# A change to a kernel

A Trainium2 kernel in raw Bass. Each change is traced through the code before it is run; then its result is given, and at the end why.

## The inputs

From the reference program:

~~~python
D_MODEL = 1024
BATCH = 1
SEQ = 1024
DEPTH = 1
BRANCH_WIDTH = D_MODEL // 2
N_BRANCHES = 3
GM_CHUNK = 128
GM_GROUPS = 8
GM_GROUP_DIM = BRANCH_WIDTH // GM_GROUPS
DN_HEADS = 4
DN_HEAD_DIM = BRANCH_WIDTH // DN_HEADS
DN_CHUNK = 64
CONV_WIDTH = 4
SB_HEADS = 8
SB_HEAD_DIM = BRANCH_WIDTH // SB_HEADS
SB_BLOCK = 128
D_FF = 4 * D_MODEL
NORM_EPS = 1e-6
PROJ_SIZES = (BRANCH_WIDTH, BRANCH_WIDTH, BRANCH_WIDTH, BRANCH_WIDTH, BRANCH_WIDTH, BRANCH_WIDTH, DN_HEADS, DN_HEADS, BRANCH_WIDTH, BRANCH_WIDTH, BRANCH_WIDTH, N_BRANCHES * D_MODEL)
P_IN = 9 * BRANCH_WIDTH + 2 * DN_HEADS + N_BRANCHES * D_MODEL
kernel_name = "hybrid_gated_gmlp_deltanet_stickbreaking"
_drawn_inputs = setup_inputs
def setup_inputs(seed: int = 0) -> dict:
    key = jax.random.key(seed)
    ks = jax.random.split(key, 16)
    f32 = jnp.float32
    nrm = lambda k, shp: jax.random.normal(k, shp, f32)
    x = nrm(ks[0], (BATCH, SEQ, D_MODEL))
    norm_g = 1.0 + 0.05 * nrm(ks[1], (DEPTH, 4, D_MODEL))
    w_in = nrm(ks[2], (DEPTH, D_MODEL, P_IN)) * D_MODEL ** -0.5
    b_in = 0.01 * nrm(ks[3], (DEPTH, P_IN))
    sgu_ln_g = 1.0 + 0.05 * nrm(ks[4], (DEPTH, BRANCH_WIDTH))
    sgu_ln_b = 0.01 * nrm(ks[5], (DEPTH, BRANCH_WIDTH))
    w_spatial = nrm(ks[6], (DEPTH, GM_GROUPS, GM_CHUNK, GM_CHUNK)) * GM_CHUNK ** -0.5
    b_spatial = 1.0 + 0.05 * nrm(ks[7], (DEPTH, GM_GROUPS, GM_CHUNK))
    conv_w = nrm(ks[8], (DEPTH, CONV_WIDTH, 3 * BRANCH_WIDTH)) * CONV_WIDTH ** -0.5
    a_log = jnp.log(jax.random.uniform(ks[9], (DEPTH, DN_HEADS), f32, 1.0, 16.0))
    dt = jnp.exp(jax.random.uniform(ks[10], (DEPTH, DN_HEADS), f32, float(np.log(1e-3)), float(np.log(1e-1))))
    dt_bias = dt + jnp.log(-jnp.expm1(-dt))
    dn_norm_g = 1.0 + 0.05 * nrm(ks[11], (DEPTH, DN_HEAD_DIM))
    w_branch = nrm(ks[12], (DEPTH, N_BRANCHES, BRANCH_WIDTH, D_MODEL)) * BRANCH_WIDTH ** -0.5
    w_out = nrm(ks[13], (DEPTH, D_MODEL, D_MODEL)) * D_MODEL ** -0.5
    w_ff1 = nrm(ks[14], (DEPTH, D_MODEL, D_FF)) * D_MODEL ** -0.5
    w_ff2 = nrm(ks[15], (DEPTH, D_FF, D_MODEL)) * D_FF ** -0.5
    return {"x": x, "norm_g": norm_g, "w_in": w_in, "b_in": b_in,
            "sgu_ln_g": sgu_ln_g, "sgu_ln_b": sgu_ln_b, "w_spatial": w_spatial, "b_spatial": b_spatial,
            "conv_w": conv_w, "a_log": a_log, "dt_bias": dt_bias, "dn_norm_g": dn_norm_g,
            "w_branch": w_branch, "w_out": w_out, "w_ff1": w_ff1, "w_ff2": w_ff2}
def setup_inputs(seed=0):
    import zlib
    import numpy as np
    out = dict(_drawn_inputs(seed))
    spreads = {}
    factors = {'b_in': 4.605, 'sgu_ln_g': 4.056, 'sgu_ln_b': 8.0, 'b_spatial': 2.834, 'dn_norm_g': 2.815}
    for name, (base, spread) in spreads.items():
        noise = np.random.default_rng([zlib.crc32(name.encode()), seed]).standard_normal(out[name].shape)
        drawn = base * np.exp(spread * noise) if base else spread * noise
        out[name] = jnp.asarray(drawn.astype(out[name].dtype))
    for name, factor in factors.items():
        out[name] = (out[name] * factor).astype(out[name].dtype)
    return out
~~~

## The kernel

This version passes the check below. Parts that the changes do not touch are left out, as marked.

~~~python
import concourse.bass as bass
from concourse import mybir
from contextlib import ExitStack
import numpy as np
P = 128
D = 1024
S = 1024
KT = D // P
HALF = 512
BW = 512
EPS = 1e-6
NCH = S // P
# ... lines 13 to 18 left out
PAIR_FF = 40
# ... lines 20 to 23 left out
ROW_GATE01 = 28
# ... lines 25 to 31 stand in the diff
V_BIN = V_NORM + 32
# ... lines 33 to 42 left out
def hybrid_decoder_layer(nc, xT, w_stream, w_bd, w_spT, cols_in, consts_in, outT):
# ... lines 44 to 47 left out
    yT = nc.dram_tensor("branch_outputs", (12, P, S), f32, kind="Internal").ap()
    x1T = nc.dram_tensor("residual", (KT, P, S), f32, kind="Internal").ap()
    top = ExitStack()
    scope = [top]
    def sb(name, shape, dt=f32):
        return scope[0].enter_context(nc.sbuf_tensor(name, shape, dt))
    def sem(name):
        return top.enter_context(nc.semaphore(name))
# ... lines 56 to 62 stand in the diff
        w_hi = [sb(f"w_hi{s}", [P, KT, P], f32r) for s in range(2)]
        w_lo = [sb(f"w_lo{s}", [P, KT, P], f32r) for s in range(2)]
        act_hi = sb("act_hi", [P, KT, S], f32r)
        act_lo = sb("act_lo", [P, KT, S], f32r)
# ... lines 67 to 74 left out
        scope[0] = ExitStack()
# ... lines 76 to 84 stand in the diff
            bd = sb("bd", [P, NCH, 8])
# ... lines 86 to 106 left out
        d_X, d_B, d_r = d_gB, d_bB, d_eg
        d_o = d_cv[2]
        scope[0] = ExitStack()
        with scope[0]:
# ... lines 111 to 119 left out
            a_from = sb("a_from", [P, P], f32r)
            a_ones = sb("a_ones", [P, P], f32r)
# ... lines 122 to 127 left out
        with scope[0]:
            g_w = sb("g_w", [P, 8, P])
            g_v = sb("g_v", [P, 4, S])
            g_u = sb("g_u", [P, 4, S])
            g_sq = [sb(f"g_sq{s}", [P, HALF]) for s in range(2)]
# ... lines 133 to 139 left out
        with scope[0]:
            y_hi = sb("y_hi", [P, 12, S], f32r)
            y_lo = sb("y_lo", [P, 12, S], f32r)
# ... lines 143 to 145 left out
        outer = ExitStack()
# ... lines 147 to 165 stand in the diff
        g_bank = [bank("gemm0"), bank("gemm1")]
        z_bank = [bank("z0"), bank("z1")]
        c_bank = bank("cumsum")
# ... lines 169 to 174 stand in the diff
        lo_ready = [sem(f"lo_ready{s}") for s in range(2)]
        blk_done = [sem(f"blk_done{s}") for s in range(2)]
        half_ready = sem("half_ready")
        bank_read = [sem(f"bank_read{s}") for s in range(2)]
        stored = [sem(f"stored{s}") for s in range(2)]
# ... lines 180 to 188 stand in the diff
        use = [sem(f"use{s}") for s in range(2)]
        small = sem("small")
        bd_mm, wbd_zero, bdT_ready = sem("bd_mm"), sem("wbd_zero"), sem("bdT_ready")
        w_sq, w_added = sem("w_sq"), sem("w_added")
# ... lines 193 to 207 left out
        pad_zero = sem("pad_zero")
# ... lines 209 to 223 stand in the diff
            eng.sem_inc(apart, 1)
# ... lines 225 to 230 stand in the diff
            sp.dma_start(w_raw[s][:], w_stream[n, s]).then_inc(raw_loaded[s], 16)
        def split_hi(act, n, s, first=False):
# ... lines 233 to 235 left out
            nc.scalar.activation(w_hi[s][:], w_raw[s][:].rearrange("p (k c) -> p k c", k=KT), ACT.Copy).then_inc(hi_ready[s], 1)
        def split_lo(dve, n, s):
            dve.wait_ge(hi_ready[s], n + 1)
            nc.vector.tensor_tensor(w_lo[s][:], w_raw[s][:].rearrange("p (k c) -> p k c", k=KT),
                                    w_hi[s][:].bitcast(f32), ALU.subtract).then_inc(lo_ready[s], 1)
# ... lines 241 to 249 left out
        def product_half(pe, n, s, hf, a_hi, a_lo, fills, ready=None):
            pe.wait_ge(bank_read[hf], 1 + fills)
            for k in range(KT):
                if ready is not None and hf == 0:
                    pe.wait_ge(*ready(k))
                product_step(pe, n, s, hf, k, a_hi, a_lo)
# ... lines 256 to 280 left out
        def pe_block(pe, n, s, a_hi, a_lo, extra):
            for hf in range(2):
                product_half(pe, n, s, hf, a_hi, a_lo, 2 * n + s + extra)
        MIX_BRANCH = 12
# ... lines 285 to 296 left out
        def pe_beside(pe, b):
            for step in b.steps():
# ... lines 299 to 301 left out
                if k == 0:
                    pe.wait_ge(bank_read[hf], 1 + 2 * n + s)
# ... lines 304 to 315 left out
        def dve_beside(dve, b):
            for step in b.steps():
# ... lines 318 to 362 stand in the diff
                nc.scalar.activation(out[:, HALF * hf:HALF * hf + HALF], d_bank[hf][:], ACT.Ln, scale=scale, bias=eps).then_inc(ln_ready, 1)
            act.wait_ge(ln_ready, 2 * i + 2)
            nc.scalar.activation(out[:], out[:], ACT.Exp, scale=-0.5).then_inc(rstd_ready, 1)
# ... lines 366 to 386 left out
        DN_FUNCS = (ACT.Identity, ACT.Identity, ACT.Gelu)
# ... lines 388 to 393 stand in the diff
            for r in range(4):
                sp.dma_start(x_sb[:, 2 * r:2 * r + 2, :], xT[2 * r:2 * r + 2].rearrange("k p s -> p k s")).then_inc(x_in[r], 16)
            sp.dma_start(cols[:], cols_in).then_inc(loaded, 16)
            sp.dma_start(consts[:], consts_in).then_inc(loaded, 16)
            sp.dma_start(wbd[:], w_bd).then_inc(loaded, 16)
# ... lines 399 to 440 left out
            for r in range(2):
                sp.dma_start(g_v[:, 2 * r:2 * r + 2, :], pT[ROW_V[r]:ROW_V[r] + 2].rearrange("k p s -> p k s")).then_inc(g_load, 16)
# ... lines 443 to 445 left out
            for b in range(8):
                sp_block(sp, PAIR_SG + b // 2, b % 2)
                if b >= 4:
                    sp.wait_ge(g_out, b - 3)
                    sp.dma_start(yT[b - 4], g_y[b % 2][:]).then_inc(g_store[b % 2], 16)
            for s in range(2):
                sp.wait_ge(g_store[s], 32)
# ... lines 453 to 460 stand in the diff
                    load_weights(sp, n + 1, s)
                    for r in range(4):
# ... lines 463 to 465 left out
                        sp.wait_ge(bank_read[hf], 1 + 2 * PAIR_BR + 12 * i + 2 * q + dd)
                        sp.dma_start(gate[r % 2][:], pT[row, :, HALF * hf:HALF * hf + HALF]).then_inc(gate_ld[r % 2], 16)
            end_phase(sp, 5)
            with sp.Fori(0, 4) as i:
                for s in range(2):
# ... lines 471 to 480 stand in the diff
            with sp.Fori(PAIR_FF, N_PAIRS - 1) as n:
# ... lines 482 to 506 stand in the diff
            act.wait_ge(small, 3)
# ... lines 508 to 512 left out
            for h in range(4):
                last = nc.scalar.activation(bt[3][:, h, :], cols[:, V_ALOG + h:V_ALOG + h + 1].broadcast_to([P, NCH]), ACT.Exp)
            last.then_inc(small, 1)
            act_block(act, N_SB - 1, 0, ACT.Identity)
            act.wait_ge(small, 12)
# ... lines 518 to 524 stand in the diff
            with act.Fori(0, 4) as i:
                b = Beside(PAIR_AT + 2 * i, AT_SLOTS, (ACT.Identity,) * 2)
                act_beside(act, b)
                for hf in range(2):
                    act.wait_ge(at_vt, 2 * i + hf + 1)
                    src = z_bank[hf][:].rearrange("p (n c) -> p n c", c=P)
# ... lines 531 to 535 left out
                def copy_z(x):
# ... lines 537 to 539 left out
                    nc.scalar.activation(a_z[x % 4][:, cols_of(x)], z_bank[x % 2][:, cols_of(x)], ACT.Copy, scale=0.125).then_inc(z_read, 1)
# ... lines 541 to 647 left out
            for b in range(4):
                for hf in range(2):
# ... lines 650 to 653 left out
                    nc.scalar.activation(g_sq[x % 2][:], g_v[:, b, HALF * hf:HALF * hf + HALF], ACT.Square).then_inc(g_act, 1)
                    act_beside(act, b8)
            act.wait_ge(g_pe, 10)
            for hf in range(2):
                nc.scalar.activation(g_rstd[:, HALF * hf:HALF * hf + HALF], d_bank[hf][:], ACT.Ln, scale=1.0 / BW, bias=eps).then_inc(g_chain, 1)
# ... lines 659 to 661 left out
            for b in range(4):
                for hf in range(2):
                    act.wait_ge(g_pe, 10 + 4 * b + hf + 1)
                    if b:
                        act.wait_ge(g_pe, 10 + 4 * b)
                    nc.scalar.activation(g_vt[:, 4 * hf:4 * hf + 4, :], z_bank[hf][:].rearrange("p (n c) -> p n c", c=P), ACT.Copy).then_inc(g_act, 1)
                act_beside(act, b8)
# ... lines 669 to 675 stand in the diff
                    n, s = PAIR_BR + 3 * i + q // 2, q % 2
# ... lines 677 to 681 left out
                    if q % 3 == 2:
                        for dd in range(2):
# ... lines 684 to 686 left out
                            nc.scalar.activation(tile_of(act_hi, d), m_acc[:, dd, :], ACT.Copy).then_inc(mh_ready, 1)
            end_phase(act, 5)
            exp_ln_tables()
            with act.Fori(0, 4) as i:
                for s in range(2):
                    n = PAIR_OUT + i
                    for hf in range(2):
                        wait_half(act, n, s, hf, 2 * n + s + HALF_BRANCH)
                        settle(act)
                        nc.scalar.activation(tile_of(mixed, 2 * i + s)[:, HALF * hf:HALF * hf + HALF], g_bank[hf][:], ACT.Copy).then_inc(bank_read[hf], 1)
                    split_hi(act, n + 1, s)
                    act.wait_ge(w_added, 2 * i + s + 1)
                    for hf in range(2):
                        act.wait_ge(bank_read[hf], 1 + 2 * n + s + 1 + MIX_BRANCH)
# ... lines 701 to 711 stand in the diff
                settle(act)
                nc.scalar.activation(tile_of(f_hi, blk)[:, HALF * hf:HALF * hf + HALF], f_t[hf][:], ACT.Copy).then_inc(f_hr, 1)
            def ff_group(g, last=False):
                with act.Fori(0, 4) as i:
                    for s in range(2):
                        n = PAIR_FF + 8 * g + i
                        for hf in range(2):
                            c = 16 * g + 4 * i + 2 * s + hf
                            wait_half(act, n, s, hf, 2 * n + s + HALF_BRANCH)
                            act.wait_ge(f_lr, 1 + 16 * g + 4 * i + 2 * s)
# ... lines 722 to 742 stand in the diff
                    pe_block(pe, i, s, act_hi, act_lo, 0)
            pe.wait_ge(small, 2)
            for hf in range(2):
                t = slice(HALF * hf, HALF * hf + HALF)
                for k in range(KT):
                    nc.tensor.matmul(z_bank[hf][:], wbd_parts[:, k, :], act_hi[:, k, t], start=(k == 0), stop=False)
                    last = nc.tensor.matmul(z_bank[hf][:], wbd_parts[:, k, :], act_lo[:, k, t], start=False, stop=(k == KT - 1))
# ... lines 750 to 753 left out
            for n in range(NCH):
                for part in range(2):
                    last = nc.tensor.matmul(c_bank[:, 8 * n:8 * n + 8], bdT[:, P * n:P * n + P], ident[0:16, 8 * part:8 * part + 8],
                                            start=(part == 0), stop=(part == 1))
            last.then_inc(bd_mm, 1)
            pe_block(pe, N_SB - 1, 0, act_hi, act_lo, 0)
# ... lines 760 to 766 stand in the diff
                pe_beside(pe, b)
                pe.wait_ge(at_loaded, 64 * i + 64)
                for hf in range(2):
                    for n in range(4):
                        last = nc.tensor.transpose(z_bank[hf][:, P * n:P * n + P], a_vT[:, P * (4 * hf + n):P * (4 * hf + n) + P], ident)
# ... lines 772 to 808 left out
                for x in range(NST + LAG):
# ... lines 810 to 812 left out
                    if 1 <= x < NST + 1:
# ... lines 814 to 820 stand in the diff
                    pe_beside(pe, b)
# ... lines 822 to 825 left out
                for j, sq in enumerate((d_eg, d_dt)):
# ... lines 827 to 833 stand in the diff
                    for g in range(2):
# ... lines 835 to 869 left out
                for n in range(NCH):
# ... lines 871 to 875 left out
                    nc.tensor.matmul(d_bank[0][:, 0:P], d_TT[:, n, :], d_vb[:, n, :], start=True, stop=False)
                    nc.tensor.matmul(d_bank[0][:, 0:P], d_wt[:, n, :], d_S[:], start=False, stop=True).then_inc(dn_scan_mm, 1)
# ... lines 878 to 880 left out
                    nc.tensor.matmul(d_bank[0][:, P:2 * P], d_kt[:, n, :], d_vn[:], start=True, stop=True).then_inc(dn_scan_mm, 1)
                    beside()
# ... lines 883 to 905 stand in the diff
            for b in range(4):
                pe.wait_ge(g_chain, 13 + 4 * b + 2)
                for hf in range(2):
# ... lines 909 to 913 left out
                    last.then_inc(g_pe, 1)
                pe_beside(pe, b8)
                pe.wait_ge(g_act, 8 + 2 * b + 2)
                for hf in range(2):
                    if b:
                        pe.wait_ge(g_out, b)
                    for m in range(4):
                        for e in range(2):
                            last = nc.tensor.matmul(d_bank[hf][64 * e:64 * e + 64, P * m:P * m + P],
# ... lines 923 to 955 stand in the diff
                    for s in range(2):
# ... lines 957 to 967 stand in the diff
            dve.wait_ge(small, 1)
            nc.vector.tensor_tensor(wbd_parts[:, :, 8:16], wbd[:], wbd_parts[:, :, 0:8].bitcast(f32), ALU.subtract).then_inc(small, 1)
            dve.wait_ge(rstd_ready, 1)
            normalised(dve, 0, x_sb, V_NORM, rstd0, hbuf)
# ... lines 972 to 980 left out
            nc.vector.tensor_tensor(bd[:], c_bank[:, 0:64].rearrange("p (n c) -> p n c", c=8),
                                    cols[:, None, V_BBD:V_BBD + 8].broadcast_to([P, NCH, 8]), ALU.add).then_inc(small, 1)
# ... lines 983 to 1177 left out
            with dve.Fori(0, 2) as i:
                for q in range(6):
                    n, s = PAIR_BR + 3 * i + q // 2, q % 2
                    for r in range(4):
                        dd, hf = divmod(r, 2)
                        acc = m_acc[:, dd, HALF * hf:HALF * hf + HALF]
# ... lines 1184 to 1190 left out
                        added = 16 * i + 8 * (q // 3) + 4 * (q % 3 - 1) + r
                        if first:
                            dve.wait_ge(ml_ready, 1 + 4 * i + 2 * (q // 3))
                        else:
                            dve.wait_ge(m_added, added)
                        nc.vector.tensor_tensor(acc if first else m_t[:], g_bank[hf][:], gate[hf][:], ALU.mult).then_inc(bank_read[hf], 1)
                        if not first:
                            dve.wait_ge(bank_read[hf], 1 + 2 * PAIR_BR + uses + 1)
                            nc.vector.tensor_tensor(acc, acc, m_t[:], ALU.add).then_inc(m_added, 1)
                    split_lo(dve, n + 1, s)
                    if q % 3 == 2:
                        for dd in range(2):
                            d = 4 * i + 2 * (q // 3) + dd
# ... lines 1204 to 1224 stand in the diff
            def ff_group(g, first=False, last=False):
                with dve.Fori(0, 4) as i:
                    for s in range(2):
                        n = PAIR_FF + 8 * g + i
                        for hf in range(2):
                            c = 16 * g + 4 * i + 2 * s + hf
                            t = slice(HALF * hf, HALF * hf + HALF)
                            dve.wait_ge(bank_read[hf], 1 + 2 * n + s + 1 + MIX_BRANCH)
                            nc.vector.tensor_tensor(f_t[hf][:], f_t[hf][:], f_t[hf][:], ALU.mult).then_inc(f_sqr, 1)
                            dve.wait_ge(f_hr, c + 1)
                            nc.vector.tensor_tensor(tile_of(f_lo, 2 * i + s)[:, t], f_t[hf][:], tile_of(f_hi, 2 * i + s)[:, t].bitcast(f32),
                                                    ALU.subtract).then_inc(f_lr, 1)
                        split_lo(dve, n + 1, s)
                def add_pair(i, split):
                    for s in range(2):
                        n = PAIR_FF + 8 * g + 4 + i
                        for hf in range(2):
                            acc = tile_of(mixed, 2 * i + s)[:, HALF * hf:HALF * hf + HALF]
                            wait_half(dve, n, s, hf, 2 * n + s + HALF_BRANCH)
                            if first:
                                nc.vector.tensor_copy(acc, g_bank[hf][:]).then_inc(bank_read[hf], 1)
                            else:
# ... lines 1247 to 1252 stand in the diff
                    add_pair(3, False)
            ff_group(0, first=True)
            with dve.Fori(1, 3) as g:
# ... lines 1256 to 1271 stand in the diff
            with pool.Fori(0, 4) as i:
                for x in range(NST + 2):
                    if x >= 2 and is_diag(STEPS[x - 2][0], STEPS[x - 2][2]):
# ... lines 1275 to 1277 left out
                        nc.gpsimd.tensor_tensor(a_A[u][:, j, c:c + P], a_A[u][:, j, c:c + P], up_strict, ALU.mult).then_inc(a_masked, 1)
                    if 1 <= x < NST and not group_of(x - 1)[2]:
# ... lines 1280 to 1283 left out
                        nc.gpsimd.tensor_tensor(a_R_lo[(x - 1) % 2][:, c:HALF], a_R[(x - 1) % 2][:, c:HALF],
                                                a_R_hi[(x - 1) % 2][:, c:HALF].bitcast(f32), ALU.subtract).then_inc(r_ready, 1)
                    if x < NST and not group_of(x)[2]:
# ... lines 1287 to 1295 left out
                        else:
# ... lines 1297 to 1299 left out
                            nc.gpsimd.tensor_tensor(a_R[x % 2][:, c:HALF], a_R[(x - 1) % 2][:, c:HALF], a_sp[x % 3][:, c:HALF], ALU.add).then_inc(r_sum, 1)
            end_phase(pool, 2)
# ... lines 1302 to 1309 stand in the diff
    from concourse.bass_utils import run_bass_kernel_spmd as run
    f = lambda a: np.asarray(a)
# ... lines 1312 to 1333 left out
    def on_all(a):
        return np.broadcast_to(a.reshape(1, -1), (P, a.size))
    bsp = np.repeat(f(b_spatial)[0].reshape(4, 2, P), 64, axis=1)
    cw = f(conv_w)[0].reshape(4, 12, P).transpose(2, 1, 0).reshape(P, 48)
    cols = np.concatenate([
        by_partition(f(norm_g)[0]), np.stack([b_in[c:c + P] for c in starts], 1),
        by_partition(f(sgu_ln_g)[0]), by_partition(f(sgu_ln_b)[0]), cw, by_partition(f(dn_norm_g)[0]),
        on_all(f(a_log)[0]), on_all(f(dt_bias)[0]), on_all(b_in[COL_BETA:COL_BETA + 8]),
# ... lines 1342 to 1348 stand in the diff
        "w_bd": np.ascontiguousarray(w_in[:, COL_BETA:COL_BETA + 8].reshape(KT, P, 8).transpose(1, 0, 2)),
        "w_spT": np.ascontiguousarray(f(w_spatial)[0].transpose(2, 0, 1)),
        "cols_in": np.ascontiguousarray(cols),
        "consts_in": consts,
# ... lines 1353 to 1361 left out
~~~

## The check

Each version is built for the chip and then run in the instruction-level simulator with its race detector on. The run must end, and the outputs must be finite and agree with the reference within bounds. A version can fail by a data race, a semaphore race, a deadlock, NaN or inf, wrong values, a read of memory that it has not written, or a refusal by the build. The simulator fills memory that was never written with NaN and refuses most reads of bytes that still belong to an earlier tile.

## Change 1, to the kernel above

~~~diff
--- before.py
+++ after.py
@@ -25,7 +25,7 @@
 ROW_GATE2 = 52
 COL_AU, COL_AV, COL_DQ, COL_BETA, COL_SQ = 0, 512, 1024, 3072, 3080
 COL_GATE = 4616
-C_ID, C_ONE, C_UPI, C_UPS, C_LOI, C_LEV = 0, 1, 2, 3, 4, 5
+C_ID, C_UPI, C_UPS, C_LOI, C_LEV = 0, 1, 2, 3, 4
 N_LEV = 7
 N_CONST = C_LEV + N_LEV
 V_NORM = 0
@@ -56,7 +56,8 @@
     with top:
         consts = sb("consts", [P, N_CONST, P])
         cols = sb("cols", [P, N_COLS])
-        ident, ones = consts[:, C_ID, :], consts[:, C_ONE, :]
+        ident = consts[:, C_ID, :]
+        ones = sb("ones", [P, P])
         eps = cols[:, V_EPS:V_EPS + 1]
         up_incl, up_strict, lo_incl = consts[:, C_UPI, :], consts[:, C_UPS, :], consts[:, C_LOI, :]
         w_raw = [sb(f"w_raw{s}", [P, KT * P]) for s in range(2)]
@@ -76,9 +77,8 @@
         with scope[0]:
             x_sb = sb("x_sb", [P, KT, S])
             sq0 = [sb(f"sq0_{s}", [P, S]) for s in range(3)]
-            ss0 = sb("ss0", [P, S])
             rstd0 = sb("rstd0", [P, S])
-            hbuf = [sb(f"hbuf{s}", [P, S]) for s in range(2)]
+            hbuf = [sb(f"hbuf{s}", [P, S]) for s in range(4)]
             wbd = sb("wbd", [P, KT, 8])
             wbd_parts = sb("wbd_parts", [P, KT, P], f32r)
             bdT = sb("bdT", [16, S])
@@ -147,19 +147,20 @@
         with outer:
             scope[0] = outer
             mixed = sb("mixed", [P, KT, S])
+            sum_sq = sb("sum_sq", [P, S])
             scope[0] = ExitStack()
             with scope[0]:
                 n_sq = [sb(f"n_sq{s}", [P, S]) for s in range(3)]
-                n_ss = sb("n_ss", [P, S])
                 n_rstd = sb("n_rstd", [P, S])
                 n_x = [sb(f"n_x{s}", [P, S]) for s in range(2)]
-                n_h = [sb(f"n_h{s}", [P, S]) for s in range(2)]
+                n_h = [sb(f"n_h{s}", [P, S]) for s in range(4)]
                 x_fin = sb("x_fin", [P, KT, S])
             scope[0] = ExitStack()
             with scope[0]:
                 f_hi = sb("f_hi", [P, KT, S], f32r)
                 f_lo = sb("f_lo", [P, KT, S], f32r)
                 f_t = [sb(f"f_t{s}", [P, HALF]) for s in range(2)]
+                f_sq = [sb(f"f_sq{s}", [P, HALF]) for s in range(2)]
         scope[0] = top
         def bank(name):
             return top.enter_context(nc.psum_tensor(name, [P, HALF], f32))
@@ -169,6 +170,7 @@
         o_bank = bank("attn_out")
         d_bank = [bank("dn0"), bank("dn1")]
         cum_bank = [c_bank, d_bank[0]]
+        ones_set = sem("ones_set")
         loaded = sem("loaded")
         raw_loaded = [sem(f"raw_loaded{s}") for s in range(2)]
         hi_ready = [sem(f"hi_ready{s}") for s in range(2)]
@@ -180,9 +182,10 @@
         staged = [sem(f"staged{s}") for s in range(2)]
         apart = sem("apart")
         phase = sem("phase")
-        sq_ready, sq_added, ss_ready = sem("sq_ready"), sem("sq_added"), sem("ss_ready")
+        sq_ready, sq_used, ss_ready = sem("sq_ready"), sem("sq_used"), sem("ss_ready")
         ln_ready, rstd_ready = sem("ln_ready"), sem("rstd_ready")
-        h_ready, hh_ready, hl_ready = sem("h_ready"), sem("hh_ready"), sem("hl_ready")
+        h_ready, hh_ready = sem("h_ready"), sem("hh_ready")
+        hl_ready = [sem(f"hl_ready{q}") for q in ("_even", "_odd")]
         x_in = [sem(f"x_in{r}") for r in range(4)]
         gw_load, gu_load = sem("gw_load"), sem("gu_load")
         ld = [sem(f"ld{s}") for s in range(2)]
@@ -209,15 +212,17 @@
         g_load, g_chain, g_pe, g_act = sem("g_load"), sem("g_chain"), sem("g_pe"), sem("g_act")
         g_masked = sem("g_masked")
         g_out, g_store = sem("g_out"), [sem(f"g_store{s}") for s in range(2)]
-        y_ld = [sem(f"y_ld{b}") for b in range(3)]
+        y_ld = [sem(f"y_ld{r}") for r in range(6)]
         yh_ready, yl_ready = sem("yh_ready"), sem("yl_ready")
         gate_ld = [sem(f"gate_ld{s}") for s in range(2)]
         gate_sig = [sem(f"gate_sig{s}") for s in range(2)]
         m_added, mh_ready, ml_ready = sem("m_added"), sem("mh_ready"), sem("ml_ready")
-        x_ld, x_used, x1_ready, x1_st = sem("x_ld"), sem("x_used"), sem("x1_ready"), sem("x1_st")
+        x_ld, x1_st = [sem(f"x_ld{r}") for r in range(4)], sem("x1_st")
+        x1_ready = [sem(f"x1_ready{q}") for q in ("_even", "_odd")]
         n_chain = sem("n_chain")
         f_relu, f_sqr, f_hr, f_lr, f_acc = sem("f_relu"), sem("f_sqr"), sem("f_hr"), sem("f_lr"), sem("f_acc")
-        out_ready, out_st = sem("out_ready"), sem("out_st")
+        out_st = sem("out_st")
+        out_ready = [sem(f"out_ready{q}") for q in ("_even", "_odd")]
         def tile_of(t, k):
             return t[:, ds(k, 1), :].rearrange("p k s -> p (k s)")
         def settle(eng):
@@ -225,6 +230,8 @@
         def end_phase(eng, k):
             eng.drain().then_inc(phase, 1)
             eng.wait_ge(phase, 5 * k)
+        def leave_phase(pe):
+            pe.drain().then_inc(phase, 1)
         def load_weights(sp, n, s, first=False):
             if not first:
                 sp.wait_ge(lo_ready[s], n)
@@ -318,45 +325,41 @@
                 blk, r = divmod(step, 16)
                 if r == 15:
                     split_lo(dve, b.n0 + blk // 2 + 1, blk % 2)
-        def norm_squares(act, i, src, buf, ready=None):
+        def norm_squares(act, i, src, buf, ready):
             for k in range(KT):
-                if ready is not None:
-                    act.wait_ge(*ready(k))
+                act.wait_ge(*ready(k))
                 if k >= 3:
-                    act.wait_ge(sq_added, 7 * max(0, i - 1) + k - 2)
+                    act.wait_ge(sq_used, 4 * i + k - 2)
                 elif i:
                     act.wait_ge(ss_ready, i)
                 nc.scalar.activation(buf[k % 3][:], src(k), ACT.Square).then_inc(sq_ready, 1)
-        def norm_add(dve, i, buf, acc):
-            for k in range(1, KT):
-                dve.wait_ge(sq_ready, 8 * max(0, i - 1) + k + 1)
-                if k > 1:
-                    dve.wait_ge(sq_added, 7 * max(0, i - 1) + k - 1)
-                elif i:
-                    dve.wait_ge(ss_ready, i)
-                nc.vector.tensor_tensor(acc[:], buf[0][:] if k == 1 else acc[:], buf[k % 3][:], ALU.add).then_inc(sq_added, 1)
-        def normalised(dve, i, src, gain, rstd, buf):
-            base = KT * min(i, 1)
-            for k in range(KT + 1):
-                if k < KT:
-                    if k >= 2:
-                        dve.wait_ge(hh_ready, base + k - 1)
-                        dve.wait_ge(hl_ready, base + k - 1)
-                    nc.vector.scalar_tensor_tensor(buf[k % 2][:], src[:, k, :], cols[:, gain + k:gain + k + 1], rstd[:],
-                                                   ALU.mult, ALU.mult).then_inc(h_ready, 1)
-                if k:
-                    dve.wait_ge(hh_ready, base + k)
-                    nc.vector.tensor_tensor(act_lo[:, k - 1, :], buf[(k - 1) % 2][:], act_hi[:, k - 1, :].bitcast(f32), ALU.subtract).then_inc(hl_ready, 1)
-        def norm_sums(pe, i, acc):
-            if i == 1:
-                pe.wait_ge(w_added, 10)
-            else:
-                pe.wait_ge(sq_added, 7 * max(0, i - 1) + 7)
+        def norm_products(pe, i, buf):
             for hf in range(2):
                 if i:
                     pe.wait_ge(ln_ready, 2 * i)
-                last = nc.tensor.matmul(d_bank[hf][:], ones, acc[:, HALF * hf:HALF * hf + HALF], start=True, stop=True)
+            for k in range(KT):
+                pe.wait_ge(sq_ready, 4 * i + k + 1)
+                for hf in range(2):
+                    last = nc.tensor.matmul(d_bank[hf][:], ones[:], buf[k % 3][:, HALF * hf:HALF * hf + HALF], start=(k == 0), stop=(k == KT - 1))
+                last.then_inc(sq_used if k < KT - 1 else ss_ready, 1)
+        def loop_sums(pe, i, added):
+            pe.wait_ge(w_added, added)
+            pe.wait_ge(ln_ready, 2 * i)
+            for hf in range(2):
+                last = nc.tensor.matmul(d_bank[hf][:], ones[:], sum_sq[:, HALF * hf:HALF * hf + HALF], start=True, stop=True)
             last.then_inc(ss_ready, 1)
+        def lower_part(ve, i, k, buf):
+            ve.wait_ge(hh_ready, KT * min(i, 1) + k + 1)
+            ve.tensor_tensor(act_lo[:, k, :], buf[k % 4][:], act_hi[:, k, :].bitcast(f32), ALU.subtract).then_inc(hl_ready[k % 2], 1)
+        def normalised(dve, i, src, gain, rstd, buf):
+            for k in range(KT + 1):
+                if k < KT:
+                    if k >= 4:
+                        dve.wait_ge(hl_ready[k % 2], 4 * min(i, 1) + k // 2 - 1)
+                    nc.vector.scalar_tensor_tensor(buf[k % 4][:], src[:, k, :], cols[:, gain + k:gain + k + 1], rstd[:],
+                                                   ALU.mult, ALU.mult).then_inc(h_ready, 1)
+                if k % 2:
+                    lower_part(nc.vector, i, k - 1, buf)
         def norm_root(act, i, out, scale=1.0 / D):
             act.wait_ge(ss_ready, i + 1)
             for hf in range(2):
@@ -388,6 +391,14 @@
         DN_SLOTS = [8.0] * 4 + [5.0] * 2 + [1.6] * 12 + [0.35] * (2 * NDS - 12) + [1.5] * (2 * NCH) + [4.0] * 2
         SG_SLOTS = [16, 12] + [3] * 8 + [8] + [8.5] * 8
         AT_SLOTS = [1.5] + [1] * (NST + LAG)
+        def add_residual(ve, k):
+            ve.wait_ge(n_chain, k + 1)
+            ve.wait_ge(ld[k % 2], 16 * (k // 2 + 1))
+            ve.tensor_tensor(mixed[:, k, :], mixed[:, k, :], n_x[k % 2][:], ALU.add).then_inc(x1_ready[k % 2], 1)
+        def add_output(ve, k):
+            ve.wait_ge(n_chain, KT + k + 1)
+            ve.wait_ge(x_ld[k // 2], 16)
+            ve.tensor_tensor(x_fin[:, k, :], x_fin[:, k, :], mixed[:, k, :], ALU.add).then_inc(out_ready[k % 2], 1)
         block = top.enter_context(nc.Block())
         @block.sync
         def _(sp):
@@ -453,8 +464,8 @@
             for s in range(2):
                 sp.wait_ge(stored[s], 1 + 16 * PAIR_BR)
             end_phase(sp, 4)
-            for b in range(3):
-                sp.dma_start(y_lo[:, 4 * b:4 * b + 4, :].bitcast(f32), yT[4 * b:4 * b + 4].rearrange("k p s -> p k s")).then_inc(y_ld[b], 16)
+            for r in range(6):
+                sp.dma_start(y_lo[:, 2 * r:2 * r + 2, :].bitcast(f32), yT[2 * r:2 * r + 2].rearrange("k p s -> p k s")).then_inc(y_ld[r], 16)
             with sp.Fori(0, 2) as i:
                 for q in range(6):
                     n, s = PAIR_BR + 3 * i + q // 2, q % 2
@@ -471,10 +482,10 @@
                     load_weights(sp, PAIR_OUT + i + 1, s)
             for k in range(KT):
                 if k >= 2:
-                    sp.wait_ge(x1_ready, k - 1)
+                    sp.wait_ge(x1_ready[k % 2], k // 2)
                 sp.dma_start(n_x[k % 2][:], xT[k]).then_inc(ld[k % 2], 16)
             for k in range(KT):
-                sp.wait_ge(x1_ready, k + 1)
+                sp.wait_ge(x1_ready[k % 2], k // 2 + 1)
                 sp.dma_start(x1T[k], mixed[:, k, :]).then_inc(x1_st, 16)
             sp.wait_ge(x1_st, 16 * KT)
             end_phase(sp, 6)
@@ -482,25 +493,26 @@
                 for s in range(2):
                     load_weights(sp, n + 1, s)
             end_phase(sp, 7)
-            sp.dma_start(x_fin[:], x1T.rearrange("k p s -> p k s")).then_inc(x_ld, 16)
+            for r in range(4):
+                sp.dma_start(x_fin[:, 2 * r:2 * r + 2, :], x1T[2 * r:2 * r + 2].rearrange("k p s -> p k s")).then_inc(x_ld[r], 16)
             for k in range(KT):
-                sp.wait_ge(out_ready, k + 1)
+                sp.wait_ge(out_ready[k % 2], k // 2 + 1)
                 sp.dma_start(outT[k], x_fin[:, k, :]).then_inc(out_st, 16)
             sp.wait_ge(out_st, 16 * KT)
         @block.scalar
         def _(act):
             exp_ln_tables()
             norm_squares(act, 0, lambda k: x_sb[:, k, :], sq0, ready=lambda k: (x_in[k // 2], 16))
+            act.wait_ge(loaded, 48)
+            norm_root(act, 0, rstd0)
             for s in range(2):
                 split_hi(act, 0, s, first=True)
-            act.wait_ge(loaded, 48)
             nc.scalar.activation(wbd_parts[:], ident[:, None, :].broadcast_to([P, KT, P]), ACT.Copy, scale=0.0).then_inc(wbd_zero, 1)
             act.wait_ge(wbd_zero, 1)
             nc.scalar.activation(wbd_parts[:, :, 0:8], wbd[:], ACT.Copy).then_inc(small, 1)
-            norm_root(act, 0, rstd0)
             for k in range(KT):
                 act.wait_ge(h_ready, k + 1)
-                nc.scalar.activation(act_hi[:, k, :], hbuf[k % 2][:], ACT.Copy).then_inc(hh_ready, 1)
+                nc.scalar.activation(act_hi[:, k, :], hbuf[k % 4][:], ACT.Copy).then_inc(hh_ready, 1)
             with act.Fori(0, N_SB - 1) as i:
                 for s in range(2):
                     act_block(act, i, s, ACT.Identity)
@@ -518,7 +530,7 @@
             nc.scalar.activation(bt[4][:], bd_gc[:], ACT.Exp).then_inc(small, 1)
             act_block(act, N_SB - 1, 1, ACT.Identity)
             end_phase(act, 1)
-            for tri, c in ((a_from, lo_incl), (a_ones, ones)):
+            for tri, c in ((a_from, lo_incl), (a_ones, ones[:])):
                 last = nc.scalar.activation(tri[:], c, ACT.Copy)
             last.then_inc(tri_ready, 1)
             exp_ln_tables()
@@ -669,7 +681,7 @@
                 act_beside(act, b8)
             end_phase(act, 4)
             for k in range(12):
-                act.wait_ge(y_ld[k // 4], 16)
+                act.wait_ge(y_ld[k // 2], 16)
                 nc.scalar.activation(y_hi[:, k, :], y_lo[:, k, :].bitcast(f32), ACT.Copy).then_inc(yh_ready, 1)
             with act.Fori(0, 2) as i:
                 for q in range(6):
@@ -701,11 +713,11 @@
                     settle(act)
                     nc.scalar.activation(n_sq[s][:], tile_of(mixed, 2 * i + s), ACT.Square).then_inc(w_sq, 1)
             norm_root(act, 1, n_rstd)
-            norm_squares(act, 2, lambda k: mixed[:, k, :], n_sq, ready=lambda k: (x1_ready, k + 1))
+            norm_squares(act, 2, lambda k: mixed[:, k, :], n_sq, ready=lambda k: (x1_ready[k % 2], k // 2 + 1))
             norm_root(act, 2, n_rstd)
             for k in range(KT):
                 act.wait_ge(h_ready, KT + k + 1)
-                nc.scalar.activation(act_hi[:, k, :], n_h[k % 2][:], ACT.Copy).then_inc(hh_ready, 1)
+                nc.scalar.activation(act_hi[:, k, :], n_h[k % 4][:], ACT.Copy).then_inc(hh_ready, 1)
             end_phase(act, 6)
             def ff_hi(blk, hf, count):
                 act.wait_ge(f_sqr, count)
@@ -722,21 +734,32 @@
                             nc.scalar.activation(f_t[hf][:], g_bank[hf][:], ACT.Relu).then_inc(bank_read[hf], 1)
                             ff_hi(2 * i + s, hf, c + 1)
                         split_hi(act, n + 1, s)
+                def sum_squares(i, s):
+                    for hf in range(2):
+                        act.wait_ge(bank_read[hf], 1 + 2 * (PAIR_FF + 8 * g + 4 + i) + s + 1 + MIX_BRANCH)
+                        act.wait_ge(w_added, 10 + 4 * i + 2 * s + hf)
+                        settle(act)
+                        nc.scalar.activation(f_sq[hf][:], tile_of(mixed, 2 * i + s)[:, HALF * hf:HALF * hf + HALF], ACT.Square).then_inc(w_sq, 1)
                 with act.Fori(0, 3 if last else 4) as i:
                     for s in range(2):
                         split_hi(act, PAIR_FF + 8 * g + 4 + i + 1, s)
+                        if last:
+                            sum_squares(i, s)
+                if last:
+                    for s in range(2):
+                        sum_squares(3, s)
             with act.Fori(0, 3) as g:
                 ff_group(g)
             ff_group(3, last=True)
             end_phase(act, 7)
-            norm_squares(act, 3, lambda k: mixed[:, k, :], n_sq)
             norm_root(act, 3, n_rstd)
         @block.tensor
         def _(pe):
+            pe.wait_ge(ones_set, 1)
+            norm_products(pe, 0, sq0)
             pe.wait_ge(loaded, 48)
-            norm_sums(pe, 0, ss0)
             for hf in range(2):
-                product_half(pe, 0, 0, hf, act_hi, act_lo, 0, ready=lambda k: (hl_ready, k + 1))
+                product_half(pe, 0, 0, hf, act_hi, act_lo, 0, ready=lambda k: (hl_ready[k % 2], k // 2 + 1))
             pe_block(pe, 0, 1, act_hi, act_lo, 0)
             with pe.Fori(1, N_SB - 2) as i:
                 for s in range(2):
@@ -760,7 +783,7 @@
             pe.wait_ge(small, 11)
             nc.tensor.matmul(z_bank[1][:, 0:32], up_incl, bd_g[:].rearrange("p h n -> p (h n)"), start=True, stop=True).then_inc(bd_mm, 1)
             pe_block(pe, N_SB - 1, 1, act_hi, act_lo, 0)
-            end_phase(pe, 1)
+            leave_phase(pe)
             pe.wait_ge(tri_ready, 1)
             with pe.Fori(0, 4) as i:
                 b = Beside(PAIR_AT + 2 * i, AT_SLOTS, (ACT.Identity,) * 2)
@@ -814,7 +837,7 @@
                         sums_above(x - 1)
                     if x >= 3 and group_of(x - 3)[2]:
                         weighted_values(x - 3)
-            end_phase(pe, 2)
+            leave_phase(pe)
             with pe.Fori(0, 4) as i:
                 b = Beside(PAIR_DN + 3 * i, DN_SLOTS, DN_FUNCS)
                 def beside():
@@ -827,7 +850,7 @@
                     pe.wait_ge(dn_sq, 3 * i + j + 1)
                     for g in range(2):
                         pe.wait_ge(dn_taken[g], 1 + DN_USES * i + j)
-                        nc.tensor.matmul(d_bank[g][:], ones, sq[:].rearrange("p n c -> p (n c)")[:, HALF * g:HALF * g + HALF],
+                        nc.tensor.matmul(d_bank[g][:], ones[:], sq[:].rearrange("p n c -> p (n c)")[:, HALF * g:HALF * g + HALF],
                                          start=True, stop=True).then_inc(dn_prod[g], 1)
                     beside()
                 for x, name in enumerate(DN_STAGES):
@@ -883,23 +906,23 @@
                 pe.wait_ge(dn_sq, 3 * i + 3)
                 pe.wait_ge(dn_scan_ev, 17 * i + 17)
                 for g in range(2):
-                    nc.tensor.matmul(d_bank[g][:], ones, d_X[:].rearrange("p n c -> p (n c)")[:, HALF * g:HALF * g + HALF],
+                    nc.tensor.matmul(d_bank[g][:], ones[:], d_X[:].rearrange("p n c -> p (n c)")[:, HALF * g:HALF * g + HALF],
                                      start=True, stop=True).then_inc(dn_prod[g], 1)
                     beside()
-            end_phase(pe, 3)
+            leave_phase(pe)
             b8 = Beside(PAIR_SG, SG_SLOTS, (ACT.Identity,) * 4)
             pe_beside(pe, b8)
             pe.wait_ge(g_load, 32)
             for hf in range(2):
                 for b in range(4):
-                    last = nc.tensor.matmul(d_bank[hf][:], ones, g_v[:, b, HALF * hf:HALF * hf + HALF], start=(b == 0), stop=(b == 3))
+                    last = nc.tensor.matmul(d_bank[hf][:], ones[:], g_v[:, b, HALF * hf:HALF * hf + HALF], start=(b == 0), stop=(b == 3))
                 last.then_inc(g_pe, 1)
             pe_beside(pe, b8)
             pe.wait_ge(g_chain, 2)
             for b in range(4):
                 for hf in range(2):
                     pe.wait_ge(g_act, 2 * b + hf + 1)
-                    nc.tensor.matmul(d_bank[hf][:], ones, g_sq[hf][:], start=(b == 0), stop=(b == 3)).then_inc(g_pe, 1)
+                    nc.tensor.matmul(d_bank[hf][:], ones[:], g_sq[hf][:], start=(b == 0), stop=(b == 3)).then_inc(g_pe, 1)
                     pe_beside(pe, b8)
             pe_beside(pe, b8)
             pe.wait_ge(g_masked, 1)
@@ -923,33 +946,39 @@
                                                     g_vt[:, 4 * hf + m, 64 * e:64 * e + 64], g_w[:, 2 * b + e, :], start=True, stop=True)
                     last.then_inc(g_pe, 1)
                 pe_beside(pe, b8)
-            end_phase(pe, 4)
+            leave_phase(pe)
             with pe.Fori(0, 2) as i:
                 for q in range(6):
                     n, s = PAIR_BR + 3 * i + q // 2, q % 2
                     pe.wait_ge(lo_ready[s], n + 1)
-                    pe.wait_ge(yl_ready, 4 * (q % 3) + 4)
                     for r in range(4):
                         dd, hf = divmod(r, 2)
                         t = slice(HALF * hf, HALF * hf + HALF)
                         pe.wait_ge(bank_read[hf], 1 + 2 * PAIR_BR + 12 * i + 2 * q + dd)
                         for k in range(4):
                             kk, y = 4 * dd + k, 4 * (q % 3) + k
+                            if r == 0:
+                                pe.wait_ge(yl_ready, y + 1)
                             nc.tensor.matmul(g_bank[hf][:], w_hi[s][:, kk, :], y_hi[:, y, t], start=(k == 0), stop=False)
                             nc.tensor.matmul(g_bank[hf][:], w_hi[s][:, kk, :], y_lo[:, y, t], start=False, stop=False)
                             last = nc.tensor.matmul(g_bank[hf][:], w_lo[s][:, kk, :], y_hi[:, y, t], start=False, stop=(k == 3))
                         last.then_inc(half_ready if r < 3 else blk_done[s], 1)
-            end_phase(pe, 5)
+            leave_phase(pe)
+            pe.wait_ge(ml_ready, 1 + KT)
+            settle(pe)
             with pe.Fori(0, 4) as i:
                 for s in range(2):
                     pe_block(pe, PAIR_OUT + i, s, act_hi, act_lo, MIX_BRANCH)
-            norm_sums(pe, 1, n_ss)
-            norm_sums(pe, 2, n_ss)
-            end_phase(pe, 6)
+            loop_sums(pe, 1, 10)
+            norm_products(pe, 2, n_sq)
+            leave_phase(pe)
             def ff_group(g):
                 with pe.Fori(0, 4) as i:
                     for s in range(2):
-                        pe_block(pe, PAIR_FF + 8 * g + i, s, act_hi, act_lo, MIX_BRANCH)
+                        n = PAIR_FF + 8 * g + i
+                        for hf in range(2):
+                            product_half(pe, n, s, hf, act_hi, act_lo, 2 * n + s + MIX_BRANCH,
+                                         ready=(lambda k: (hl_ready[k % 2], 4 + k // 2 + 1)) if s == 0 else None)
                 pe.wait_ge(f_lr, 1 + 16 * g + 16)
                 settle(pe)
                 with pe.Fori(0, 4) as i:
@@ -957,11 +986,10 @@
                         pe_block(pe, PAIR_FF + 8 * g + 4 + i, s, f_hi, f_lo, MIX_BRANCH)
             with pe.Fori(0, 4) as g:
                 ff_group(g)
-            end_phase(pe, 7)
-            norm_sums(pe, 3, n_ss)
+            leave_phase(pe)
+            loop_sums(pe, 3, 11 + 16)
         @block.vector
         def _(dve):
-            norm_add(dve, 0, sq0, ss0)
             for s in range(2):
                 split_lo(dve, 0, s)
             dve.wait_ge(loaded, 48)
@@ -1204,21 +1232,19 @@
                             dve.wait_ge(mh_ready, d + 1)
                             nc.vector.tensor_tensor(tile_of(act_lo, d), m_acc[:, dd, :], tile_of(act_hi, d).bitcast(f32), ALU.subtract).then_inc(ml_ready, 1)
             end_phase(dve, 5)
-            nc.vector.memset(n_ss[:], 0.0).then_inc(w_added, 1)
+            nc.vector.memset(sum_sq[:], 0.0).then_inc(w_added, 1)
             with dve.Fori(0, 4) as i:
                 for s in range(2):
                     split_lo(dve, PAIR_OUT + i + 1, s)
                     dve.wait_ge(w_sq, 2 * i + s + 1)
                     dve.wait_ge(w_added, 2 * i + s + 2)
-                    nc.vector.tensor_tensor(n_ss[:], n_ss[:], n_sq[s][:], ALU.add).then_inc(w_added, 1)
+                    nc.vector.tensor_tensor(sum_sq[:], sum_sq[:], n_sq[s][:], ALU.add).then_inc(w_added, 1)
             dve.wait_ge(rstd_ready, 2)
             for k in range(KT):
                 nc.vector.scalar_tensor_tensor(mixed[:, k, :], mixed[:, k, :], cols[:, V_NORM + 8 + k:V_NORM + 9 + k], n_rstd[:],
                                                ALU.mult, ALU.mult).then_inc(n_chain, 1)
-                dve.wait_ge(n_chain, k + 1)
-                dve.wait_ge(ld[k % 2], 16 * (k // 2 + 1))
-                nc.vector.tensor_tensor(mixed[:, k, :], mixed[:, k, :], n_x[k % 2][:], ALU.add).then_inc(x1_ready, 1)
-            norm_add(dve, 2, n_sq, n_ss)
+                if k % 2 == 0:
+                    add_residual(nc.vector, k)
             dve.wait_ge(rstd_ready, 3)
             normalised(dve, 2, mixed, V_NORM + 16, n_rstd, n_h)
             end_phase(dve, 6)
@@ -1247,6 +1273,14 @@
                                 nc.vector.tensor_tensor(acc, acc, g_bank[hf][:], ALU.add).then_inc(bank_read[hf], 1)
                         if split:
                             split_lo(dve, n + 1, s)
+                        if last:
+                            for hf in range(2):
+                                c, t = 4 * i + 2 * s + hf, slice(HALF * hf, HALF * hf + HALF)
+                                dve.wait_ge(w_sq, 8 + c + 1)
+                                dve.wait_ge(w_added, 11 + c)
+                                nc.vector.tensor_tensor(sum_sq[:, t], sum_sq[:, t], f_sq[hf][:], ALU.add).then_inc(w_added, 1)
+                if last:
+                    nc.vector.memset(sum_sq[:], 0.0).then_inc(w_added, 1)
                 with dve.Fori(0, 3 if last else 4) as i:
                     add_pair(i, True)
                 if last:
@@ -1256,16 +1290,17 @@
                 ff_group(g)
             ff_group(3, last=True)
             end_phase(dve, 7)
-            norm_add(dve, 3, n_sq, n_ss)
             dve.wait_ge(rstd_ready, 4)
             for k in range(KT):
                 nc.vector.scalar_tensor_tensor(mixed[:, k, :], mixed[:, k, :], cols[:, V_NORM + 24 + k:V_NORM + 25 + k], n_rstd[:],
                                                ALU.mult, ALU.mult).then_inc(n_chain, 1)
-                dve.wait_ge(n_chain, KT + k + 1)
-                dve.wait_ge(x_ld, 16)
-                nc.vector.tensor_tensor(x_fin[:, k, :], x_fin[:, k, :], mixed[:, k, :], ALU.add).then_inc(out_ready, 1)
+                if k % 2 == 0:
+                    add_output(nc.vector, k)
         @block.gpsimd
         def _(pool):
+            nc.gpsimd.memset(ones[:], 1.0).then_inc(ones_set, 1)
+            for k in range(1, KT, 2):
+                lower_part(nc.gpsimd, 0, k, hbuf)
             end_phase(pool, 1)
             nc.gpsimd.memset(a_k[:], 0.0).then_inc(pad_zero, 1)
             nc.gpsimd.memset(a_v[:], 0.0).then_inc(pad_zero, 1)
@@ -1302,8 +1337,16 @@
             end_phase(pool, 3)
             pool.wait_ge(gw_load, 16)
             nc.gpsimd.tensor_tensor(g_w[:], g_w[:], up_incl[:, None, :].broadcast_to([P, 8, P]), ALU.mult).then_inc(g_masked, 1)
-            for k in range(4, 8):
-                end_phase(pool, k)
+            end_phase(pool, 4)
+            end_phase(pool, 5)
+            for k in range(1, KT, 2):
+                add_residual(nc.gpsimd, k)
+            for k in range(1, KT, 2):
+                lower_part(nc.gpsimd, 2, k, n_h)
+            end_phase(pool, 6)
+            end_phase(pool, 7)
+            for k in range(1, KT, 2):
+                add_output(nc.gpsimd, k)
 def kernel(x, norm_g, w_in, b_in, sgu_ln_g, sgu_ln_b, w_spatial, b_spatial, conv_w, a_log, dt_bias, dn_norm_g,
            w_branch, w_out, w_ff1, w_ff2):
     import concourse.bacc as bacc
@@ -1342,7 +1385,7 @@
         bsp.transpose(1, 0, 2).reshape(P, 4 * P), np.full((P, 1), EPS, np.float32)], axis=1)
     p, c = np.arange(P)[:, None], np.arange(P)[None, :]
     levels = [(c >> (v + 1) == p >> (v + 1)) & ((c >> v) % 2 == 1) & ((p >> v) % 2 == 0) for v in range(N_LEV)]
-    consts = np.stack([p == c, p >= 0 * c, p <= c, p < c, p >= c, *levels], axis=1).astype(np.float32)
+    consts = np.stack([p == c, p <= c, p < c, p >= c, *levels], axis=1).astype(np.float32)
     arrays = {
         "xT": np.ascontiguousarray(x[0].T.reshape(KT, P, S)),
         "w_stream": w_stream,
~~~

### Trace

1. The diff in order.
   - Constants: `C_ONE` goes, `ones` becomes its own [P, P] SBUF tensor, and the host stack loses one plane.
   - Buffers: `ss0` and `n_ss` go, `hbuf` and `n_h` grow to four slots, and `sum_sq` (in `outer`) and `f_sq` are new.
   - Semaphores: `ones_set` and `sq_used` are new; `hl_ready`, `x1_ready`, `out_ready` split by parity; `y_ld` becomes 6 and `x_ld` 4.
   - `leave_phase` increments `phase` without waiting; only PE uses it, for all seven phases.
   - Norms 0 and 2 sum squares on PE into `d_bank`; norms 1 and 3 use `sum_sq` through `loop_sums`.
   - Odd tiles of the lower part, the residual and the output move to GpSimd.
   - SP splits two loads; PE waits per tile on `yl_ready` and `hl_ready`.
   - The last FF group squares and adds inside its loop.

2. Constants. `C_ID, C_UPI, C_UPS, C_LOI, C_LEV = 0, 1, 2, 3, 4` gives `N_CONST` = 4 + 7 = 11. The host stacks `p == c, p <= c, p < c, p >= c` and 7 levels, also 11, in that order. `ones` is written by `memset(ones[:], 1.0).then_inc(ones_set, 1)`. PE waits on it first. ACT reads `ones[:]` for `a_ones` only after `end_phase(act, 1)`, which counts the GpSimd drain placed after the memset. Every writer precedes its reader.

3. Space. Per partition, the `outer` region becomes `mixed` 32 + `sum_sq` 4 + `n_sq` 12 + `n_rstd` 4 + `n_x` 8 + `n_h` 16 + `x_fin` 32 = 108 KiB. The FF scope is 36 + 64 + 4 + 4 = 108 KiB. It was 100 KiB before the change. The y scope already holds 96 KiB in two tensors plus left-out ones. The fixed printed tensors (`w_raw`, `w_hi`, `w_lo`, `act_hi`, `act_lo`) are 88 KiB, so 196 KiB plus small ones. The left-out top-level tensors prevent a full sum. If `m_acc` [P, 2, S], two half-width gates and `m_t` live in the y scope, that scope reaches 110 KiB and already sets the peak. The initial scope gains 4 KiB on a much smaller printed total. No overflow shows, though the sum is not complete.

4. Norm 0 squares. ACT writes `sq0[k % 3]`; from k=3 it waits `sq_used` >= k - 2. At k=3 it needs 1, which product 0 gives. At k=7 it needs 5, which product 4 gives, and that product read slot 1. PE waits `sq_ready` >= k + 1. Product 7 increments `ss_ready` instead, leaving `sq_used` at 7.

5. Norm 2 uses base 4·2 = 8 for both counts. `sq_ready` is exactly 8 after norm 0, since norm 1 uses `w_sq`. `sq_used` is only 7. Does the mismatch hang? At k=3 ACT waits for 9, meaning product 1 rather than product 0; product 1 needs `sq_ready` 10, already issued at k=1. At k=7 it waits for 13, product 5, needing square 5. The wait is one product stricter and still attainable. The slots are safe with one product to spare.

6. `d_bank` reuse. The sums alternate `start=(k == 0)` in two separate banks, so no group clears another's written bits; the Trainium skill limits one `first_mm` clear to its own bank. `norm_root` increments `ln_ready` twice per norm, so `loop_sums` 1, products 2 and `loop_sums` 3 wait for 2, 4 and 6. `ss_ready` runs 1, 2, 3, 4, matching `i + 1`. A bank is not rewritten under ACT's `Ln` read.

7. Lower parts. DVE lowers 0, 2, 4, 6 at k=1, 3, 5, 7; GpSimd lowers 1, 3, 5, 7. Refill at k=4 waits even >= 1 (tile 0), k=5 odd >= 1 (tile 1), k=7 odd >= 2 (tile 3). Norm 2 adds 4. Each semaphore has one incrementing engine. The lowering waits `hh_ready`, so ACT's read of the slot is also over. PE waits `hl_ready[k % 2]` >= k//2 + 1, plus 4 in FF. All operands are SBUF, and GpSimd already does a `tensor_tensor` subtract of this kind into `a_R_lo`. No cyclic wait forms: ACT makes `hh_ready` from `h_ready` alone.

8. Can PE, no longer waiting at phase ends, make `phase` reach 5k early by incrementing twice?
   - Phase 2 begins with `tri_ready`, which ACT issues after passing phase 1.
   - Phase 3 needs `dn_sq`, and phase 4 needs `g_load`, which SP issues after `end_phase(sp, 3)`.
   - Phase 5 needs `yl_ready`, whose data come from SP loads after phase 4.
   - Phase 6 needs `w_added` 10, after DVE passes 5; phase 7 needs ACT's ReLU reads, after 6.

   So PE's next increment always follows an honest 5k. The lines that open the DN loop on PE are partly left out; the printed work there is `pe_beside`, gated by `bank_read`.

9. PE's early reads in phase 6. `pe.wait_ge(ml_ready, 1 + KT)` covers eight lower tiles and the initial 1 that the passing waits `1 + 4 * i + ...` imply. Each lower tile follows `mh_ready`, so `act_hi` is also complete. `g_bank` is guarded by `bank_read`. The y tiles: `yl_ready` >= y + 1 is waited during r=0, for y = 4(q%3) to 4(q%3)+3; later r values reuse those four. ACT's `y_ld[k // 2]` matches six two-tile loads.

10. Residual. At k=2 SP waits `x1_ready[0]` >= 1 before refilling `n_x[0]`; at k=7 it waits odd >= 3, tile 5. GpSimd waits `n_chain` k + 1 and the load. ACT squares tile k only after its own parity count. DVE's later read of GpSimd-written odd tiles follows `rstd_ready` 3, hence all squares. SP finishes `x1_st` before phase 6, so FF's overwrite of `mixed` is ordered.

11. Last FF group. `w_added` is 10 after norm 1 (initial 1, memset, eight adds), again with the initial 1 implied by the old wait for 10. The new memset makes 11, and 16 adds make 27 = `11 + 16`. With c = 4i + 2s + hf, ACT waits 10 + c before reusing `f_sq[hf]`; that value means add c - 2 is finished. DVE waits `w_sq` 9 + c and `w_added` 11 + c. ACT's read of `mixed` waits for the accumulator's `bank_read` count at the same n and s.

12. Could that loop hang? For (i, s) DVE adds two halves, splits n+1, then waits for squares. ACT splits high n+1, then squares after the two adds. The high split precedes both waits, and the adds precede DVE's wait. At i=3 neither side splits, and `sum_squares(3, s)` matches `add_pair(3, False)`. The order closes.

13. Output. `n_rstd` and `x_fin` alias FF tensors, but ACT and SP write them after phase 7, which includes PE's drain. PE's late `loop_sums` reads `sum_sq`, which lies in `outer` and is aliased by neither. Each `x_ld[r]` covers two tiles; `out_ready` parity counts match SP's `k // 2 + 1`.

14. No fault was followed to failure. The riskiest access is PE running past phase ends, above all its phase 6 read of `act_lo`, closed by `pe.wait_ge(ml_ready, 1 + KT)`. The remaining doubt is space and left-out uses. The forecast is a pass.

Verdict before the run: it passes the check (chance of passing: 86 in 100).

### Result

The version passed the check.

## Why change 1 passed

A near version failed with a data race:

~~~text
RaceCondition: Single-core race (core 0)
READ(cols) without proper synchronization with prior op WRITE(cols) that updates loaded to 16, but this READ only waited on loaded >= 0. The prior op is SDMA packets on HWDGE queue of SP (qSPDynamicHW) engines 0,1,2,3,4,5,6,7,8,9,10,11,12,13,14,15 (#4 on engine 0).
Prior Instruction I-56 :  SP DMACopy out=[dt.float32@cols_set:[[678, 128], [1, 678]]] in=[dt.float32@cols_in_set:[[678, 128], [1, 678]]] queue=qSPDynamicHW mode=Copy oob_is_err=True cce_op=AluOpType.bypass single_packet=False ant_dge_precooked=True  update:S[loaded]+=16
[cut]
~~~

From that version to this one:

~~~diff
--- before.py
+++ after.py
@@ -504,8 +504,8 @@
             exp_ln_tables()
             norm_squares(act, 0, lambda k: x_sb[:, k, :], sq0, ready=lambda k: (x_in[k // 2], 16))
+            act.wait_ge(loaded, 48)
             norm_root(act, 0, rstd0)
             for s in range(2):
                 split_hi(act, 0, s, first=True)
-            act.wait_ge(loaded, 48)
             nc.scalar.activation(wbd_parts[:], ident[:, None, :].broadcast_to([P, KT, P]), ACT.Copy, scale=0.0).then_inc(wbd_zero, 1)
             act.wait_ge(wbd_zero, 1)
~~~

The easiest place to break was the first norm's root on ScalarE. `norm_root` uses `bias=eps` in its `Ln`, and `eps = cols[:, V_EPS:V_EPS + 1]`, so the activation reads `cols`, which SP fills by DMA.

In the kernel before the change, ACT ran `act.wait_ge(loaded, 48)` before `norm_root(act, 0, rstd0)`. PE also waited for it before `norm_sums(pe, 0, ss0)`, so `ss_ready` implied the load. Now `norm_products(pe, 0, sq0)` precedes PE's `pe.wait_ge(loaded, 48)`, and PE's only waits up to its end are on `ones_set` and `sq_ready`. `ss_ready` therefore no longer proves that `cols` has landed. The root also moved ahead of the weight split, so ACT's own wait has to move with it. Here it stands directly before the root.

The near version differs only in leaving that wait after the root. Its message reports READ(cols) that "only waited on loaded >= 0" against SP's DMACopy. The reader is cut; likely it is the `Ln` reading `eps`.

The message supplies the rule: the read must be synchronized with the write, here by a wait on the write's semaphore. The DMA page agrees that only the full count proves landing; `loaded` counts three loads, hence 48.

On a chip. No chip run of this version is shown, and a pass in the simulator leaves that open.

The trace in hindsight. The forecast was right. The counts in steps 4 to 7 and 10 to 12 agree with the printed code: for example, `sq_used` stands at 7 before norm 2, and `w_added` ends at 27.

The deciding place was missed. Step 1 omits ACT's reordered wait, and step 6 follows `norm_root` through `ss_ready` and `ln_ready` without asking who fills `cols` for `bias=eps`. Step 14 names another access as riskiest.

Step 3 left the space sum open; the build settles it for this version. Steps 9 and 11 inferred initial counts of 1 from older waits, and step 8 relied on `dn_sq` without its printed producer; the clean run supports them.

To carry over. When a wait or a block is moved earlier or later on an engine, list every operand of the instructions it crosses, including activation `bias` tensors, and check that some remaining wait still covers each DMA load. A semaphore raised by another engine's compute instruction covers it only if that engine was already ordered after the load, for example by its own wait or through another engine's.
